# A change to a kernel

A Trainium2 kernel in raw Bass. Each change is traced through the code before it is run; then its result is given, and at the end why.

## The inputs

From the reference program:

~~~python
D_MODEL = 1024
BATCH = 1
SEQ = 256
DEPTH = 2
GRID_W = 64
CTX_LEN = 256
N_MIXERS = 3
EPS = 1e-6
ROPE_BASE = 10000.0
Q_BLOCK = 128
N_MOD = 6
MLA_HEADS = 8
MLA_NOPE = 128
MLA_ROPE = 64
MLA_V = 128
MLA_Q_RANK = 384
MLA_KV_RANK = 256
HG_HEADS = 8
HG_DK = D_MODEL // HG_HEADS
HG_DV = D_MODEL // HG_HEADS
HG_CHUNK = 64
DF_HEADS = 8
DF_DQK = D_MODEL // (2 * DF_HEADS)
DF_DV = 2 * DF_DQK
D_FF = -(-(8 * D_MODEL) // (3 * 256)) * 256
N_MLA = (DEPTH + N_MIXERS - 1) // N_MIXERS
N_HG = (DEPTH + N_MIXERS - 2) // N_MIXERS
N_DF = DEPTH // N_MIXERS
A_HEADS = 8
A_KV_HEADS = 2
A_GROUP = A_HEADS // A_KV_HEADS
A_HEAD_DIM = 64
A_WIDTH = A_HEADS * A_HEAD_DIM
A_KV_WIDTH = A_KV_HEADS * A_HEAD_DIM
A_SCALE = A_HEAD_DIM ** -0.5
ROPE_THETA = 10000.0
ROPE_FREQS = A_HEAD_DIM // 4
B_GROUPS = 4
B_WIDTH = D_MODEL // 2
B_GROUP_DIM = B_WIDTH // B_GROUPS
POOL_WINDOWS = (2, 4, 8, 16)
EVEN_IN = A_WIDTH + 2 * A_KV_WIDTH + B_WIDTH
EVEN_OUT = A_WIDTH + B_WIDTH
C_HEADS = 16
def setup_inputs(seed=0):
    out = dict(first_inputs(seed))
    for name, value in second_inputs(seed + 1).items():
        if name != "x":
            out[name + "_2"] = value
    return out
def setup_inputs(seed=0):
    import zlib
    import numpy as np
    out = dict(_drawn_inputs(seed))
    spreads = {}
    factors = {'norm1_w': 4.713,
     'norm2_w': 5.658,
     'mla_q_norm_w': 8.0,
     'mla_kv_norm_w': 8.0,
     'mla_qn_w': 8.0,
     'mla_qr_w': 8.0,
     'mla_kn_w': 8.0,
     'mla_kr_w': 8.0,
     'hg_o_norm_w': 25.567,
     'a_q_gain_2': 64.0,
     'a_k_gain_2': 63.711,
     'na_rel_bias_2': 27.593,
     'moe_b_group_2': 64.0,
     'moe_b_expert_2': 58.384,
     'ctx_2': 4.573,
     'c_ctx_2': 5.497,
     'ada_b_2': 8.0,
     'norm_mix_g_2': 6.349,
     'norm_ffn_g_2': 8.0,
     'pool_w_2': 4.028,
     'pool_scale_2': 8.0,
     'odd_w_in_2': 3.927,
     'odd_w_out_2': 3.906,
     'moe_w_group_2': 6.681,
     'moe_w_expert_2': 6.608,
     'moe_w1_2': 6.276,
     'moe_w3_2': 5.834,
     'moe_w2_2': 5.814}
    for name, (base, spread) in spreads.items():
        noise = np.random.default_rng([zlib.crc32(name.encode()), seed]).standard_normal(out[name].shape)
        drawn = base * np.exp(spread * noise) if base else spread * noise
        out[name] = jnp.asarray(drawn.astype(out[name].dtype))
    for name, factor in factors.items():
        out[name] = (out[name] * factor).astype(out[name].dtype)
    return out
~~~

## The kernel

This version passes the check below. Parts that the changes do not touch are left out, as marked.

~~~python
import math
from collections import namedtuple
import numpy as np
import concourse.bass as bass
from concourse import mybir
F32 = mybir.dt.float32
I32 = mybir.dt.int32
ALU = mybir.AluOpType
ACT = mybir.ActivationFunctionType
AX = mybir.AxisListType
P = 128
D = 1024
KD = D // P
S = 256
T = 2 * S
NT = T // P
# ... lines 17 to 20 left out
QR, KVR, ROPE = 384, 256, 64
MLA_IN = QR + KVR + ROPE
HD = 64
# ... lines 24 to 26 left out
NG, EPG, DE = 4, 8, 512
NE = NG * EPG
# ... lines 29 to 32 left out
SLOTS = 6
SLOT = 2048
SPOTS = 8
# ... lines 36 to 48 left out
    at, out = 0, {}
# ... lines 50 to 112 left out
class Signal:
    def __init__(self, nc, name):
        self.sem = nc.alloc_semaphore(name)
        self.base = FIRST
    def at(self, n):
        return n + self.base
    def passed(self, n):
        self.base += n
# ... lines 121 to 127 left out
def build(nc, io, out):
    act_, dve_, pe_ = nc.scalar, nc.vector, nc.tensor
# ... lines 130 to 133 left out
    RING = sb("RING", [P, SLOTS, SLOT])
    BIG = sb("BIG", [P, FB * T])
    WORK = sb("WORK", [P, KD * T])
# ... lines 137 to 139 left out
    MODS = sb("MODS", [P, 4, 48, 2])
# ... lines 141 to 149 left out
    def vec(name, a=0, b=None):
        x, y = VEC[name]
        return V[:, x + a:(y if b is None else x + b)]
    IDENT, ONES, PAIR, TURN, TRI = (con(n) for n in ("ident", "ones", "pair", "turn", "tri"))
    COS, SIN = con("cos"), con("sin")
    signals = {}
    def sig(name):
        if name not in signals:
            signals[name] = Signal(nc, name)
        return signals[name]
    loaded = [sig(f"loaded{s}") for s in range(SPOTS)]
    used = [sig(f"used{s}") for s in range(SPOTS)]
# ... lines 162 to 180 left out
    def tile(s, k, n, at=0):
        return RING[:, s, at:at + k * n].rearrange("p (k n) -> p k n", k=k)
    def passed(**counts):
        for name, n in counts.items():
            signals[name].passed(n)
    def half(w):
        return slice(w * S, (w + 1) * S)
    with nc.Block() as block:
        @block.sync
        def _(sp):
            for s in signals.values():
                sp.sem_inc(s.sem, FIRST)
    def ada_of(layer):
        return io["ada_w"][layer] if layer == 0 else io["ada_rows"][layer - 1]
    def ada_bias(layer, at, n):
        x = VEC["ada_b"][0] + 48 * layer
        return V[:, bass.ds(at + x, n)].unsqueeze(2).broadcast_to([P, n, 2])
# ... lines 198 to 207 left out
    def opening(early):
# ... lines 209 to 215 left out
        with nc.Block() as block:
# ... lines 217 to 252 left out
            def _(act):
# ... lines 254 to 256 left out
                for k in range(0, KD, 2):
                    act_.activation(WORK[:, k * T:(k + 1) * T], X[:, k, :], ACT.Square).then_inc(sig("squared").sem, 1)
# ... lines 259 to 269 left out
            def _(dve):
                chain = Chain(dve, sig("dve_step"))
                dve.wait_ge(sig("x_in").sem, sig("x_in").at(32))
                for k in range(1, KD, 2):
                    dve_.tensor_tensor(WORK[:, k * T:(k + 1) * T], X[:, k, :], X[:, k, :], ALU.mult) \
# ... lines 275 to 281 left out
                chain(dve_.tensor_tensor(MODS[:, 0, 0:16, :], PB[:, 5, 0:32].rearrange("p (n w) -> p n w", w=2),
                                         vec("ada_b", 0, 16).unsqueeze(2).broadcast_to([P, 16, 2]), ALU.add))
                for w in range(2):
                    last = dve_.scalar_tensor_tensor(
                        out=GAIN[:, w, :], in0=MODS[:, 0, KD:2 * KD, w], scalar=1.0, in1=vec("norm1", 0, KD),
                        op0=ALU.add, op1=ALU.mult)
# ... lines 288 to 290 left out
                for k in range(KD):
                    last = dve_.tensor_scalar(A[:, k, half(0)], A[:, k, half(0)], GAIN[:, 0, k:k + 1],
                                              piece(0, 0, k, 0), ALU.mult, ALU.add)
                last.then_inc(sig("normed").sem, 1)
        passed(cvec_in=16, consts_in=16, x_in=32, inputs_in=16, silued=1, squared=KD // 2, staged=KD // 2, summed=1,
               rooted=1, chunk_made=4, drained=4, mod_flipped=4, dve_step=2, spread=KD, gained=1, normed=1,
               chunk_in0=32, chunk_in1=32, chunk_in2=32, chunk_in3=32)
    def piece(layer, i, k, w):
        return MODS[:, layer, KD * i + k, w:w + 1]
    def act_roots(act, items, n):
        act.wait_ge(sig("summed").sem, sig("summed").at(n + 1))
        for j, (src, _, _, total, _, width, r) in enumerate(items):
            w = src[0].shape[-1]
            last = act_.activation(ROOT[0:r, j, 0:w], total, ACT.Sqrt, bias=con("eps")[0:r], scale=1.0 / width)
        last.then_inc(sig("rooted").sem, 1)
# ... lines 306 to 312 stand in the diff
        streams = t // S
        n_tiles = 0
        if product:
            weights, nk, src, gate_layer, gate, tp = product
            n_tiles = nk // 2
            pairs = (n_tiles - 2) // 2
            tail = list(range(1 + 2 * pairs, n_tiles))
            final = (n_tiles - 1) % 2
        def sp_part(sp):
            def load(s, i, turn):
                sp.wait_ge(*of(f"used{s}", turn))
                sp.dma_start(RING[:, s, :], weights[i]).then_inc(loaded[s].sem, 16)
            if product:
                with sp.Fori(0, pairs) as i:
                    for j in range(2):
# ... lines 328 to 333 stand in the diff
                free(sp)
            rest(sp)
        def pe_part(pe):
            def multiply(s, i, turn, first):
                pe.wait_ge(*of(f"loaded{s}", 16 * (turn + 1)))
                for r in range(2):
                    for m in range(KD):
                        last = pe_.matmul(PB[:, m, 0:tp], tile(s, 2, D)[:, r, m * P:(m + 1) * P],
                                          src(2 * i + r), start=first and r == 0, stop=False)
                last.then_inc(used[s].sem, 1)
            def add_squares(k):
                if product or k % 2 == 0:
                    pe.wait_ge(*of("squared", k + 1 if product else k // 2 + 1))
                else:
                    pe.wait_ge(*of("staged", k // 2 + 1))
                last = pe_.matmul(PB[:, 0, 0:t], ONES, WORK[:, k * T:k * T + t], start=k == 0, stop=k == KD - 1)
                if k == KD - 1:
                    last.then_inc(sig("summed").sem, 1)
            if product:
                multiply(0, 0, 0, True)
                with pe.Fori(0, pairs) as i:
# ... lines 355 to 359 left out
                pe.wait_ge(*of(f"loaded{final}", 16 * (i // 2 + 1)))
                for m in range(KD):
                    for r in range(2):
                        last = pe_.matmul(PB[:, m, 0:tp], tile(final, 2, D)[:, r, m * P:(m + 1) * P],
# ... lines 364 to 372 left out
        def act_part(act):
            act_.activation(SMALL[:, 639:640], con("eps"), ACT.Sqrt)
            for k in range(0, KD, 1 if product else 2):
                if product:
                    act.wait_ge(*of("added", k + 1))
                act_.activation(WORK[:, k * T:k * T + t], X[:, k, 0:t], ACT.Square).then_inc(sig("squared").sem, 1)
            act.wait_ge(*of("summed", 1))
            act_.activation(ROOT[:, 0, 0:t], PB[:, 0, 0:t], ACT.Sqrt, bias=con("eps"), scale=1.0 / D) \
                .then_inc(sig("rooted").sem, 1)
            for k in range(KD):
                act.wait_ge(*of("spread", k + 1))
                for w in range(streams):
# ... lines 385 to 390 stand in the diff
                        .then_inc(sig("staged").sem, 1)
            for w in range(streams):
                last = dve_.scalar_tensor_tensor(
                    out=GAIN[:, w, :], in0=MODS[:, layer, KD * scale:KD * scale + KD, w], scalar=1.0, in1=gain,
                    op0=ALU.add, op1=ALU.mult)
            last.then_inc(sig("gained").sem, 1)
            if product:
                for m in range(KD):
                    dve.wait_ge(*of("product_made", m + 1))
                    for c in range(tp // S):
                        last = dve_.scalar_tensor_tensor(
                            out=X[:, m, half(c)], in0=PB[:, m, half(c)], scalar=piece(gate_layer, gate, m, c),
                            in1=X[:, m, half(c)], op0=ALU.mult, op1=ALU.add)
                    last.then_inc(sig("added").sem, 1)
            dve.wait_ge(*of("gained", 1))
            dve.wait_ge(*of("rooted", 1))
            dve_.reciprocal(ROOT[:, 0, 0:t], ROOT[:, 0, 0:t]).then_inc(sig("inverted").sem, 1)
            dve.wait_ge(*of("inverted", 1))
            for k in range(KD):
                for w in range(streams):
                    last = dve_.scalar_tensor_tensor(out=A[:, k, half(w)], in0=X[:, k, half(w)], scalar=GAIN[:, w, k:k + 1],
                                                     in1=ROOT[:, 0, half(w)], op0=ALU.mult, op1=ALU.mult)
                last.then_inc(sig("spread").sem, 1)
        def ready(pe, k):
            pe.wait_ge(*of("normed", k + 1))
# ... lines 416 to 421 stand in the diff
            loaded[s].passed(16 * count)
        passed(product_made=KD if product else 0, added=KD if product else 0, squared=KD if product else KD // 2,
# ... lines 424 to 429 stand in the diff
    def feed_free(sides):
        def free(sp):
            for j, side in enumerate(sides):
                for a in range(2):
                    side_tile(sp, 2 + 2 * j + a, side, 0, a)
        return free
    def feed_rest(w13, sides, context=False):
        def rest(sp):
            for s in range(2):
                sp.dma_start(RING[:, s, :], w13[s]).then_inc(loaded[s].sem, 16)
            for c in sorted({side // 2 for side in sides}):
                sp.dma_start(WIDE[:, c].rearrange("p w k -> p (w k)"), io["cwide"][c]).then_inc(sig("wide_in").sem, 16)
            if context:
                sp.dma_start(X[:, :, half(1)], io["ctxT_2"].rearrange("p (k t) -> p k t", k=KD)) \
                    .then_inc(sig("inputs_in").sem, 16)
        return rest
# ... lines 446 to 456 stand in the diff
                def side_loads(share, i):
                    for j, x in share:
                        s = 2 + 2 * j + x
# ... lines 460 to 473 stand in the diff
            def _(pe):
                def turn(i, first):
                    for s in range(2):
                        pe.wait_ge(loaded[s].sem, loaded[s].at(16 * (i + 1)))
                        pe.wait_ge(sig("h_made").sem, sig("h_made").at(2 * i + s - 1))
                        for j in range(2):
                            for k in range(KD):
                                if first and s + j == 0:
                                    join.ready(pe, k)
                                last = pe_.matmul(PB[:, 2 * s + j, 0:t], tile(s, KD, P, j * KD * P)[:, k, :],
                                                  A[:, k, 0:t], start=k == 0, stop=k == KD - 1)
                        last.then_inc(used[s].sem, 1)
                join.pe(pe)
                turn(0, True)
                with pe.Fori(1, turns) as i:
                    turn(i, False)
            @block.scalar
            def _(act):
                join.act(act)
                act.wait_ge(sig("wide_in").sem, sig("wide_in").at(16 * len(pairs)))
                for c in pairs:
                    act_.activation(WIDE[:, c], WIDE[:, c], ACT.Silu).then_inc(sig("wide_silued").sem, 1)
                with act.Fori(0, turns) as i:
                    for s in range(2):
                        act.wait_ge(used[s].sem, used[s].at(i + 1))
                        act.wait_ge(sig("h_made").sem, sig("h_made").at(2 * i + s - 1))
# ... lines 500 to 540 stand in the diff
            loaded[s].passed(16 * turns)
        passed(silu_made=FB, h_made=FB, inputs_in=16 if context else 0)
        return w2, FB, lambda i: hidden[:, i, 0:t], layer, 5, t
    PR, PT = ([w[:, i * NT * T:(i + 1) * NT * T].rearrange("p (a b) -> p a b", a=NT) for w in (WORK, MORE)]
              for i in range(2))
    OT = BIG[:, 0:KD * T].rearrange("p (k t) -> p k t", t=T)
    OWN = BIG[:, KD * T:FB * T]
    PEAK, SHARE = [SMALL[:, 0:8], SMALL[:, 16:24]], [SMALL[:, 8:16], SMALL[:, 24:32]]
    def own(at, k, n=T):
# ... lines 550 to 557 left out
    def pe_scores(pe, n, tiles, pairs, b):
        for t in range(tiles):
            k0 = first_key(t)
            for j, (q, k) in enumerate(pairs):
                last = pe_.matmul(PB[:, tiles * b + t, k0:T], q[:, t * P:(t + 1) * P], k[:, k0:T],
                                  start=j == 0, stop=j == len(pairs) - 1)
# ... lines 564 to 592 left out
    def act_exps(act, n, tiles, scale, scores, b):
        act.wait_ge(sig("peaked").sem, sig("peaked").at(n + 1))
        for t in range(tiles):
            last = act_.activation(PR[b][:, t, first_key(t):T], scores(t, b), ACT.Exp, bias=PEAK[b][:, 4 + t:5 + t],
                                   scale=scale, accum_out=SHARE[b][:, t:t + 1])
# ... lines 598 to 619 left out
    def mla(gate_layer):
        scale = 1.0 / math.sqrt(P + ROPE)
# ... lines 622 to 637 left out
        LSUM, LROOT = (SMALL[:, 32 + 12 * i:44 + 12 * i].rearrange("p (t j) -> p t j", t=NT) for i in range(2))
        HSUM, HROOT = (SMALL[:, 64 + 32 * i:96 + 32 * i].rearrange("p (b j) -> p b j", b=2) for i in range(2))
        ROPES = SMALL[:, 384:384 + 4 * ROPE].rearrange("p (a t q) -> p a t q", a=2, t=2)
        HEAD_PEAK, HEAD_SHARE = (SMALL[:, 128 + 32 * i:160 + 32 * i].rearrange("p (b j) -> p b j", b=2) for i in range(2))
# ... lines 642 to 656 left out
        with nc.Block() as block:
            @block.sync
            def _(sp):
# ... lines 660 to 662 left out
                sp.dma_start(RING[:, 5, :], ada_of(0)[5, 0]).then_inc(loaded[5].sem, 16)
                sp.wait_ge(sig("unit_made").sem, sig("unit_made").at(4 * NT))
                for a in range(2):
                    sp.dma_start(RING[:, 3 + a, :], ada_of(0)[4, a]).then_inc(loaded[3 + a].sem, 16)
                sp.wait_ge(sig("unit_made").sem, sig("unit_made").at(8 * NT))
                sp.dma_start(RING[:, 2, :], ada_of(0)[5, 1]).then_inc(loaded[2].sem, 16)
                sp.dma_start(RING[:, 0, :], io["mla_w_o"][0]).then_inc(loaded[0].sem, 16)
                for h in range(2, HEADS):
                    for a in range(2):
                        s = side_spot(h, a)
                        sp.wait_ge(used[s].sem, used[s].at(h // 2))
                        sp.dma_start(RING[:, s, :], ada_of(0)[4 + h, a]).then_inc(loaded[s].sem, 16)
                sp.wait_ge(sig("late_in").sem, sig("late_in").at(16))
            @block.tensor
            def _(pe):
# ... lines 678 to 762 left out
                def side_products(h):
                    if h:
                        pe.wait_ge(sig("mod_added").sem, sig("mod_added").at(h))
                    for a in range(2):
# ... lines 767 to 769 left out
                        last.then_inc(used[s].sem, 1)
# ... lines 771 to 783 left out
            def _(act):
# ... lines 785 to 790 left out
                for t in range(NT):
                    act.wait_ge(sig("latent_made").sem, sig("latent_made").at(t + 1))
                    for j, (a, b) in enumerate(latents):
                        last = act_.activation(LSQ[:, a:b], latent(t)[:, a:b], ACT.Square, scale=float(b - a) ** -0.5,
                                               accum_out=LSUM[:, t, j:j + 1])
# ... lines 796 to 802 left out
                def unit_out(u):
                    g, t, bank = u // NT, u % NT, 4 * (u % 2)
                    heads = slice(4 * g, 4 * g + 4)
                    for n, (dst, gain) in enumerate(((KNT[:, heads, own_rows(t)], vec("mla_kn")),
# ... lines 807 to 810 left out
                        act_.activation(dst, PB[:, bank + 1 + n, 0:blocks * P].rearrange("p (h n) -> p h n", h=blocks),
                                        ACT.Copy, scale=gain).then_inc(sig("unit_copied").sem, 1)
                for u in range(units):
# ... lines 814 to 818 left out
                    act_.activation(SQ[:, b, 0:2 * T], PBF[:, (bank + 1) * T:(bank + 3) * T], ACT.Square,
                                    scale=float(P) ** -0.5)
                    act.wait_ge(sig("unit_made").sem, sig("unit_made").at(4 * u + 4))
                    act_.activation(SQ[:, b, 2 * T:2 * T + S], PB[:, bank + 3, 0:S], ACT.Square,
                                    scale=float(ROPE) ** -0.5).then_inc(sig("unit_squared").sem, 1)
# ... lines 824 to 829 left out
                for h in range(HEADS):
                    bank, b = 3 * (h % 2), h % 2
                    act.wait_ge(sig("peaked").sem, sig("peaked").at(2 * h + 1))
                    for t in range(2):
                        last = act_.activation(PRB[b][:, t, :], PB[:, bank + t, :], ACT.Exp, bias=HEAD_PEAK[:, b, 4 + t:5 + t],
                                               scale=scale, accum_out=HEAD_SHARE[:, b, t:t + 1])
                    last.then_inc(sig("exped").sem, 1)
                    act.wait_ge(sig("peaked").sem, sig("peaked").at(2 * h + 2))
                    for t in range(2):
                        c = slice(t * S, (t + 1) * S)
                        last = act_.activation(PRB[b][:, 2, c], PB[:, bank + 2, c], ACT.Exp,
                                               bias=HEAD_PEAK[:, b, 6 + t:7 + t], scale=scale,
                                               accum_out=HEAD_SHARE[:, b, 2 + t:3 + t])
# ... lines 843 to 848 left out
                    act.wait_ge(used[s].sem, used[s].at(h // 2 + 1))
# ... lines 850 to 853 left out
            def _(dve):
# ... lines 855 to 881 left out
                for u in range(units):
# ... lines 883 to 885 left out
                    dve_.tensor_reduce(HSUM[:, b, 8:12], SQ[:, b, 2 * T:2 * T + S].rearrange("p (h n) -> p h n", n=ROPE),
                                       AX.X, ALU.add).then_inc(sig("unit_summed").sem, 1)
# ... lines 888 to 896 left out
                    shares = HROOT[:, b, 8:12].unsqueeze(2).broadcast_to([P, 4, ROPE])
# ... lines 898 to 920 left out
                for h in range(HEADS):
# ... lines 922 to 928 left out
                    if h:
                        dve.wait_ge(sig("mod_flipped").sem, sig("mod_flipped").at(h))
                        dve_.tensor_tensor(MODS[:, 0, 12 + 4 * h:16 + 4 * h, :], PB[:, 7, 0:8].rearrange("p (n w) -> p n w", w=2),
                                           ada_bias(0, 12 + 4 * h, 4), ALU.add).then_inc(sig("mod_added").sem, 1)
# ... lines 933 to 941 left out
                dve_.tensor_tensor(MODS[:, 0, 44:48, :], PB[:, 7, 0:8].rearrange("p (n w) -> p n w", w=2),
                                   ada_bias(0, 44, 4), ALU.add).then_inc(sig("mod_added").sem, 1)
# ... lines 944 to 950 left out
        passed(latent_made=NT, latent_squared=NT, latent_rooted=NT, latent_normed=NT, latent_flipped=NT, latent_copied=NT,
# ... lines 952 to 954 left out
               mod_added=n, dve_step=steps, late_in=16)
        return io["mla_w_o"], KD, lambda i: OT[:, i, :], gate_layer, 2, T
    EVEN_ROWS = MORE[:, 0:2 * 640].rearrange("p (i n) -> p i n", i=2)
    def even_free(sp):
        for s in (2, 3, 4):
            sp.dma_start(RING[:, s, :], io["even_w_in_2"][s]).then_inc(loaded[s].sem, 16)
        sp.dma_start(EVEN_ROWS.rearrange("p i n -> p (i n)"), io["even_rows"]).then_inc(sig("gains_in").sem, 16)
        sp.dma_start(SIL[:].rearrange("p a b -> p (a b)")[:, 0:4 * P], io["pool_w_2"]).then_inc(sig("bias_in").sem, 16)
    def even_rest(sp):
        for s in range(2):
            sp.dma_start(RING[:, s, :], io["even_w_in_2"][s]).then_inc(loaded[s].sem, 16)
    def even_mixer(join, layer):
        QK = 2 * S + P
        KG, VB, QT, U, MIX = own(0, 2), own(2 * T, NT, P), own(3 * T, 4), own(7 * T, NT), own(11 * T, 1)
        scale, heads = float(HD) ** -0.5, 8
# ... lines 970 to 972 left out
        SUM, ROOTS = (SMALL[:, 32 * i:32 * i + 32].rearrange("p (b j) -> p b j", b=2) for i in range(2))
        HEAD_PEAK, HEAD_SHARE = (SMALL[:, 128 + 32 * i:160 + 32 * i].rearrange("p (b j) -> p b j", b=2) for i in range(2))
# ... lines 975 to 986 left out
        with nc.Block() as block:
            @block.sync
            def _(sp):
                join.sp(sp)
                sp.wait_ge(sig("row_made").sem, sig("row_made").at(3 * NT))
                sp.dma_start(RING[:, 0, :], io["even_w_out_2"][0]).then_inc(loaded[0].sem, 16)
            @block.tensor
            def _(pe):
# ... lines 995 to 1055 left out
                def mix(g):
# ... lines 1057 to 1078 left out
            def _(act):
# ... lines 1080 to 1086 left out
                for t in range(NT):
# ... lines 1088 to 1095 left out
                    act_.activation(SQ[:, 0:T], PB[:, bank, :], ACT.Square, scale=float(HD) ** -0.5) \
# ... lines 1097 to 1103 left out
                for h in range(heads):
                    bank, b, r = 3 * (h % 2), h % 2, slice((h % 2) * HD, (h % 2 + 1) * HD)
                    for j in range(2):
                        act.wait_ge(sig("peaked").sem, sig("peaked").at(2 * h + j + 1))
                        for t in range(2):
                            x = slice(t * T, (t + 1) * T) if j == 0 else slice(2 * T + t * S, 2 * T + (t + 1) * S)
                            i = 2 * j + t
                            last = act_.activation(PRB[b][:, x], PBF[:, bank * T + x.start:bank * T + x.stop], ACT.Exp,
                                                   bias=HEAD_PEAK[:, b, 4 + i:5 + i], scale=scale,
                                                   accum_out=HEAD_SHARE[:, b, i:i + 1])
# ... lines 1114 to 1119 left out
                        act_.activation(PTB[b][:, x:y], PBF[:, bank * T + x:bank * T + y], ACT.Copy) \
                            .then_inc(sig("turned").sem, 1)
                    if h % 2:
                        g = h // 2
                        act.wait_ge(sig("projected").sem, sig("projected").at(g + 1))
                        act_.activation(OT[:, 4 + g, :], PB[:, 7, :], ACT.Copy, scale=vec("pool", g, g + 1)) \
                            .then_inc(sig("mixed").sem, 1)
                    act.wait_ge(sig("weighted").sem, sig("weighted").at(h + 1))
                    act_.activation(OT[r, h // 2, :], PB[r, 6, :], ACT.Copy).then_inc(sig("carried").sem, 1)
            @block.vector
            def _(dve):
                chain = Chain(dve, sig("dve_step"))
                dve.wait_ge(sig("gains_in").sem, sig("gains_in").at(16))
                for t in range(2):
                    for dst, gains, table in ((COSG, 0, cos_rows), (SING, 1, sin_rows)):
                        last = dve_.tensor_tensor(by_head(dst[:, t, :]), by_head(EVEN_ROWS[:, gains, :]),
                                                  table[:, t, :].unsqueeze(1).broadcast_to([P, 10, HD]), ALU.mult)
                chain(last)
                join.dve(dve)
                for t in range(NT):
                    bank, b = 4 * (t % 2), t % 2
                    dve.wait_ge(sig("row_squared").sem, sig("row_squared").at(t + 1))
                    dve_.tensor_reduce(SUM[:, b, 0:10], by_head(SQ), AX.X, ALU.add).then_inc(sig("row_summed").sem, 1)
                    dve.wait_ge(sig("row_rooted").sem, sig("row_rooted").at(t + 1))
                    chain(dve_.reciprocal(ROOTS[:, b, 0:10], ROOTS[:, b, 0:10]))
                    shares = ROOTS[:, b, 0:10].unsqueeze(2).broadcast_to([P, 10, HD])
                    dve_.tensor_tensor(by_head(HN[:, 0:T]), by_head(PB[:, bank, :]), shares[:, 0:8], ALU.mult)
                    chain(dve_.tensor_tensor(by_head(HN[:, T:QK]), by_head(PB[:, bank + 1, 0:P]), shares[:, 8:10], ALU.mult))
                    if t < 2:
                        x, y, op = H1, H2, ALU.add
# ... lines 1150 to 1161 left out
                for h in range(heads):
                    bank, b = 3 * (h % 2), h % 2
                    for j in range(2):
# ... lines 1165 to 1167 left out
                        dve_.tensor_scalar(HEAD_PEAK[:, b, 4 + 2 * j:6 + 2 * j], HEAD_PEAK[:, b, 2 * j:2 * j + 2], scale, None,
# ... lines 1169 to 1181 left out
        passed(row_made=3 * NT, row_kept=NT, row_squared=NT, row_summed=NT, row_rooted=NT, row_normed=NT, row_flipped=NT,
               row_copied=NT, gains_in=16, bias_in=16, pooled=4, pool_copied=4, projected=4, mixed=4, scored=2 * n, peaked=2 * n,
               exped=2 * n, shared=2 * n, flipped=2 * n, turned=2 * n, weighted=n, carried=n,
               dve_step=1 + 2 * NT + 2 + 4 * heads)
        return io["even_w_out_2"], KD, lambda i: OT[:, i, :], layer, 2, T
    def odd_early(sp):
        sp.dma_start(RING[:, 0, :], io["odd_w_in_2"][0, :, 0:2 * D]).then_inc(loaded[0].sem, 16)
        sp.dma_start(RING[:, 1, 0:D], io["odd_w_in_2"][0, :, 2 * D:3 * D]).then_inc(loaded[1].sem, 16)
    def odd_mixer(join, layer):
        QB, KB, VB, SC, BI = own(0, 1, S), own(S, 1), own(S + T, NT, P), own(S + 2 * T, 4), own(S + 6 * T, 4)
        w_in = io["odd_w_in_2"]
        scale = float(HD) ** -0.5
# ... lines 1194 to 1198 left out
        with nc.Block() as block:
            @block.sync
            def _(sp):
                join.sp(sp)
                sp.dma_start(BI[:, :, 0:S], bias[0]).then_inc(sig("bias_in").sem, 16)
                with sp.Fori(1, KD) as m:
                    sp.wait_ge(used[0].sem, used[0].at(m))
                    sp.dma_start(RING[:, 0, :], w_in[m, :, 0:2 * D]).then_inc(loaded[0].sem, 16)
                    sp.wait_ge(used[1].sem, used[1].at(m))
                    sp.dma_start(RING[:, 1, 0:D], w_in[m, :, 2 * D:3 * D]).then_inc(loaded[1].sem, 16)
# ... lines 1209 to 1212 left out
            def _(pe):
                def project(m, first):
# ... lines 1215 to 1222 left out
                    last.then_inc(used[0].sem, 1)
# ... lines 1224 to 1228 left out
                    last.then_inc(used[1].sem, 1)
# ... lines 1230 to 1246 left out
            def _(act):
                join.act(act)
                with act.Fori(0, KD) as m:
                    act.wait_ge(used[0].sem, used[0].at(m + 1))
                    act_.activation(QB, PB[:, 4, 0:S], ACT.Copy)
                    act_.activation(KB, PB[:, 5, :], ACT.Copy)
                    act.wait_ge(used[1].sem, used[1].at(m + 1))
# ... lines 1254 to 1288 left out
        passed(biased=2 * KD, bias_in=16 * KD, staged=KD, act_step=2 * KD, dve_step=each * KD,
               **{n: 2 * KD for n in ATTEND})
# ... lines 1291 to 1296 left out
    def hgrn2_head(h):
        def loads(sp):
            for part, (a, b) in enumerate(HEAD_PARTS):
                sp.dma_start(head_part(h, part), io["hg_w_in"][h, :, a:b]).then_inc(loaded[3 * h + part].sem, 16)
        return loads
    def hgrn2(join, layer):
# ... lines 1303 to 1325 left out
        OSUM, OROOT = SMALL[:, 128:130], SMALL[:, 160:162]
# ... lines 1327 to 1349 left out
        with nc.Block() as block:
            @block.sync
            def _(sp):
                join.sp(sp)
                for h in range(2, HEADS):
                    for part, (a, b) in enumerate(HEAD_PARTS):
                        s = 3 * (h % 2) + part
                        sp.wait_ge(used[s].sem, used[s].at(h // 2))
                        sp.dma_start(head_part(h, part), io["hg_w_in"][h, :, a:b]).then_inc(loaded[s].sem, 16)
                sp.wait_ge(used[0].sem, used[0].at(HEADS // 2))
                sp.dma_start(RING[:, 0, :], io["hg_w_o"][0]).then_inc(loaded[0].sem, 16)
            @block.tensor
            def _(pe):
# ... lines 1363 to 1367 left out
                def release_part(h, part, last):
                    last.then_inc(used[3 * (h % 2) + part].sem, 1)
# ... lines 1370 to 1494 left out
            def _(act):
# ... lines 1496 to 1498 left out
                act_.activation(SMALL[:, 2 * KD:4 * KD], LBD, ACT.Sigmoid, scale=-1.0).then_inc(sig("staged").sem, 1)
                def gate(h):
                    par = h % 2
                    act.wait_ge(used[3 * par].sem, used[3 * par].at(h // 2 + 1))
# ... lines 1503 to 1519 left out
                def value(h):
                    s = 3 * (h % 2) + 2
                    act.wait_ge(used[s].sem, used[s].at(h // 2 + 1))
# ... lines 1523 to 1525 left out
                def out_squares(h):
                    act.wait_ge(sig("summed_up").sem, sig("summed_up").at(h + 1))
                    for a in range(2):
                        last = act_.activation(EX[:, 1, a, 0:P], PB[:, 7, a * P:(a + 1) * P], ACT.Square, scale=float(P) ** -0.5,
                                               accum_out=OSUM[:, a:a + 1])
# ... lines 1531 to 1533 left out
                def out(h):
                    act.wait_ge(sig("out_flipped").sem, sig("out_flipped").at(h + 1))
                    act_.activation(OTH[:, h, :], PB[:, 7, S:T], ACT.Copy, scale=vec("hg_o")).then_inc(sig("out_copied").sem, 1)
# ... lines 1537 to 1662 left out
        passed(act_step=1, staged=1, bounded=1, forgot=n, gated=n, logged=n, q_made=n, queried=n, valued=n, scanned=2 * n,
               exped=2 * n, levelled=2 * n, level_exped=2 * n, decayed=2 * n, read_in=2 * n, levels_ready=2 * n,
               kx_flipped=n, kx_copied=n, state_made=n, state_copied=n, products=2 * n, masked=2 * n, attended=2 * n,
               cross_made=2 * n, cross_copied=2 * n, summed_up=n, out_squared=n, out_rooted=n, out_normed=n,
               out_flipped=n, out_copied=n, dve_step=n + 1)
# ... lines 1668 to 1673 left out
    def experts(join, layer, moe, t):
# ... lines 1675 to 1690 left out
        free = [2 * NT * P]
# ... lines 1692 to 1703 left out
        WIDE, MEM, WT, RK = small(nt, NG, EPG), small(nt, NG, EPG), small(nt, NG, EPG), small(nt, NE + 4)
# ... lines 1705 to 1709 left out
        pairs = NE // 2
        turns = pairs // 2
# ... lines 1712 to 1723 left out
        with nc.Block() as block:
# ... lines 1725 to 1733 left out
            def _(sp):
# ... lines 1735 to 1737 left out
                with sp.Fori(0, every) as r:
                    with sp.Fori(0, turns) as i:
                        for e in range(4):
                            for part in range(PARTS):
                                s, lap = spot(e, part)
                                sp.wait_ge(used[s].sem, used[s].at(laps * (turns * r + i) + lap))
# ... lines 1744 to 1748 left out
            def _(pe):
# ... lines 1750 to 1781 left out
                def hidden(turn, n, g, e, b):
                    pe.wait_ge(sig("expert_h").sem, sig("expert_h").at(n))
                    for k in range(KD):
                        if e % 2 == 0 and k % 4 == 0:
                            pe.wait_ge(sig("xg_copied").sem, sig("xg_copied").at(2 * g + k // 4 + 1))
                        for m in range(2):
# ... lines 1788 to 1792 left out
                            if k % 4 == 3:
                                last.then_inc(used[s].sem, 1)
# ... lines 1795 to 1799 left out
                def outputs(turn, n, e):
                    pe.wait_ge(sig("h_copied").sem, sig("h_copied").at(n + 1))
                    pe.wait_ge(sig("y_copied").sem, sig("y_copied").at(n))
                    for k in range(4):
# ... lines 1804 to 1809 left out
                        if k % 2:
                            last.then_inc(used[s].sem, 1)
# ... lines 1812 to 1844 left out
            def _(act):
# ... lines 1846 to 1858 left out
                def silu(turn, e):
                    s, lap = spot(e, 3)
                    act.wait_ge(used[s].sem, used[s].at(laps * turn + lap + 1))
# ... lines 1862 to 1866 left out
                def y_out(turn, b, e):
                    s, lap = spot(e, 5)
                    act.wait_ge(used[s].sem, used[s].at(laps * turn + lap + 1))
# ... lines 1870 to 1891 left out
            def _(dve):
# ... lines 1893 to 1953 left out
                def add(g, k):
# ... lines 1955 to 1965 left out
                with dve.Fori(0, every) as r:
# ... lines 1967 to 1983 left out
                    dve.wait_ge(sig("picked").sem, sig("picked").at(pairs * r + pairs + 2))
                    dve.wait_ge(sig("weighed").sem, sig("weighed").at(pairs * r + pairs))
                    dve_.tensor_scalar(RK, RK, -float(CAP), None, ALU.add).then_inc(sig("rank_in").sem, 1)
# ... lines 1987 to 1989 left out
        passed(bias_in=16, projected=1, token_flipped=nt, token_copied=nt, routed=1, ranked=1, peaked=1,
               group_exped=1, second_in=1, second_exped=1, dve_step=router_steps, rounds_in=1, cleared=2)
# ... lines 1992 to 1995 left out
        with nc.Block() as block:
            @block.sync
            def _(sp):
                for s in counted:
                    sp.sem_clear(s.sem)
                    sp.sem_inc(s.sem, FIRST)
        for s in counted:
            s.base = FIRST
    def final_norm():
        with nc.Block() as block:
# ... lines 2006 to 2013 left out
            def _(act):
                act_.activation(SMALL[:, 639:640], con("eps"), ACT.Sqrt)
                for k in range(0, KD, 2):
                    act_.activation(WORK[:, k * T:k * T + S], X[:, k, 0:S], ACT.Square).then_inc(sig("squared").sem, 1)
                act.wait_ge(sig("summed").sem, sig("summed").at(1))
                act_.activation(ROOT[:, 0, 0:S], PB[:, 0, 0:S], ACT.Sqrt, bias=con("eps"), scale=1.0 / D) \
                    .then_inc(sig("rooted").sem, 1)
            @block.tensor
            def _(pe):
                for k in range(KD):
# ... lines 2024 to 2027 left out
                    last = pe_.matmul(PB[:, 0, 0:S], ONES, WORK[:, k * T:k * T + S], start=k == 0, stop=k == KD - 1)
                last.then_inc(sig("summed").sem, 1)
            @block.vector
            def _(dve):
                for k in range(1, KD, 2):
                    dve_.tensor_tensor(WORK[:, k * T:k * T + S], X[:, k, 0:S], X[:, k, 0:S], ALU.mult) \
# ... lines 2034 to 2037 left out
                for k in range(KD):
                    dve_.scalar_tensor_tensor(out=A[:, k, 0:S], in0=X[:, k, 0:S], scalar=vec("final", k, k + 1),
                                              in1=ROOT[:, 0, 0:S], op0=ALU.mult, op1=ALU.mult).then_inc(sig("spread").sem, 1)
        passed(squared=KD // 2, staged=KD // 2, summed=1, rooted=1, inverted=1, spread=KD, stored=16 * KD // 2)
    def nothing(sp):
        pass
    w13, w2 = io["ffn_w13"], io["ffn_w2"]
    opening(mla_early)
# ... lines 2046 to 2055 stand in the diff
    final_norm()
def experts_laid_out(i):
    w = np.empty((2, NE, PARTS, P, SLOT), np.float32)
    for m, name in enumerate(("moe_w1_2", "moe_w3_2")):
        cut = i[name].reshape(2, NE, 2, 4, P, DE).transpose(0, 1, 2, 4, 3, 5)
        w[:, :, m:4:2] = cut.reshape(2, NE, 2, P, SLOT)
    cut = i["moe_w2_2"].reshape(2, NE, 2, 2, P, D).transpose(0, 1, 2, 4, 3, 5)
    w[:, :, 4:6] = cut.reshape(2, NE, 2, P, SLOT)
    return w
def layouts(i):
# ... lines 2066 to 2073 left out
    def modulators(a):
        return np.stack([[[rows(w[h * DE:(h + 1) * DE, c:c + T]) for h in range(2)] for c in range(0, 6 * D, T)]
# ... lines 2076 to 2080 left out
    vecs = {
        "norm1": blocks(i["norm1_w"]), "norm2": blocks(i["norm2_w"]), "mla_q": blocks(i["mla_q_norm_w"]),
        "mla_kv": blocks(i["mla_kv_norm_w"]), "mla_qn": blocks(i["mla_qn_w"]), "mla_qr": twice(i["mla_qr_w"]),
        "mla_kn": blocks(i["mla_kn_w"]), "mla_kr": twice(i["mla_kr_w"]), "hg_o": blocks(i["hg_o_norm_w"]),
        "hg_lb": blocks(i["hg_lb_logits"]), "mix": blocks(i["norm_mix_g_2"]), "ffn": blocks(i["norm_ffn_g_2"]),
# ... lines 2086 to 2142 left out
~~~

## The check

Each version is built for the chip and then run in the instruction-level simulator with its race detector on. The run must end, and the outputs must be finite and agree with the reference within bounds. A version can fail by a data race, a semaphore race, a deadlock, NaN or inf, wrong values, a read of memory that it has not written, or a refusal by the build. The simulator fills memory that was never written with NaN and refuses most reads of bytes that still belong to an earlier tile.

## Change 1, to the kernel above

~~~diff
--- before.py
+++ after.py
@@ -306,7 +306,31 @@
     def first_rows(sp, w, before):
         sp.wait_ge(used[0].sem, used[0].at(before))
         sp.dma_start(RING[:, 0, :], w[0]).then_inc(loaded[0].sem, 16)
-    def boundary(product, gain, layer, shift, scale, t, free, rest):
+    def side_shares(sides):
+        spots = [(j, x) for j in range(len(sides)) for x in range(2)]
+        return spots[:len(sides)], spots[len(sides):]
+    def side_dots(dve, of, sides, share, i, chunk):
+        dots = 8 * len(sides)
+        for j, x in share:
+            s, side = 2 + 2 * j + x, sides[j]
+            dve.wait_ge(*of(f"loaded{s}", 16 * (i + 1)))
+            if x == 0:
+                dve.wait_ge(*of("mod_added", len(sides) * (i - 1) + j + 1))
+            for b in range(2):
+                for w in range(2):
+                    n = 8 * j + 4 * x + 2 * b + w
+                    dve.wait_ge(*of("dotted", dots * i + n - 3))
+                    dve_.scalar_tensor_tensor(
+                        out=JUNK[:, n % 4, :], in0=RING[:, s, b * D:(b + 1) * D], scalar=1.0,
+                        in1=WIDE[:, side // 2, w, :], op0=ALU.mult, op1=ALU.mult,
+                        accum_out=DOTS[:, j, n % 8:n % 8 + 1]).then_inc(sig("dotted").sem, 1)
+            dve.wait_ge(*of("dotted", dots * i + n + 1))
+            dve.sem_inc(used[s].sem, 1)
+            if x == 1:
+                dve_.tensor_tensor(MODS[:, side, bass.ds(4 * chunk, 4), :],
+                                   DOTS[:, j, :].rearrange("p (n w) -> p n w", w=2),
+                                   ada_bias(side, 4 * chunk, 4), ALU.add).then_inc(sig("mod_added").sem, 1)
+    def boundary(product, gain, layer, shift, scale, t, free, rest, sides=()):
         at = {name: signal.base for name, signal in signals.items()}
         def of(name, n):
             return signals[name].sem, at[name] + n
@@ -328,6 +352,8 @@
                         load((1 + j) % 2, 2 * i + 1 + j, i + (1 + j) // 2)
                 for i in tail:
                     load(i % 2, i, i // 2)
+                for s in range(2, 2 + 2 * len(sides)):
+                    sp.wait_ge(*of(f"used{s}", 1))
                 free(sp)
                 sp.wait_ge(*of("product_made", KD))
             else:
@@ -385,6 +411,8 @@
                     last = act_.activation(A[:, k, half(w)], A[:, k, half(w)], ACT.Identity, bias=piece(layer, shift, k, w))
                 last.then_inc(sig("normed").sem, 1)
         def dve_part(dve):
+            for share in side_shares(sides):
+                side_dots(dve, of, sides, share, 0, 11)
             if not product:
                 for k in range(1, KD, 2):
                     dve_.tensor_tensor(WORK[:, k * T:k * T + t], X[:, k, 0:t], X[:, k, 0:t], ALU.mult) \
@@ -416,6 +444,10 @@
         def multiplied(eng):
             if product:
                 eng.wait_ge(*of("product_made", KD))
+        for s in range(2, 2 + 2 * len(sides)):
+            used[s].passed(1)
+            loaded[s].passed(16)
+        passed(mod_added=len(sides), dotted=8 * len(sides))
         for s in range(2 if product else 0):
             count = (n_tiles + 1 - s) // 2
             used[s].passed(count - (s == final))
@@ -424,6 +456,7 @@
                staged=0 if product else KD // 2, summed=1, rooted=1, gained=1, inverted=1, spread=KD, normed=KD)
         return Boundary(sp_part, pe_part, act_part, dve_part, ready, multiplied)
     WIDE = MORE[:].rearrange("p (c w k) -> p c w k", c=2, w=2)
+    JUNK = WORK[:].rearrange("p (b k) -> p b k", k=D)
     DOTS = SMALL[:, 0:16].rearrange("p (j n) -> p j n", j=2)
     def side_tile(sp, s, side, i, a):
         sp.dma_start(RING[:, s, :], ada_of(side)[i, a]).then_inc(loaded[s].sem, 16)
@@ -446,11 +479,10 @@
     def feed_forward(join, w13, w2, layer, t, context=False, sides=()):
         hidden = BIG[:, 0:FB * T].rearrange("p (n t) -> p n t", t=T)
         turns = FB // 2
-        n_sides, dots = len(sides), 8 * len(sides)
-        spots = [(j, x) for j in range(n_sides) for x in range(2)]
-        shares = spots[:n_sides], spots[n_sides:]
+        n_sides, shares = len(sides), side_shares(sides)
         pairs = sorted({side // 2 for side in sides})
-        JUNK = WORK[:].rearrange("p (b k) -> p b k", k=D)
+        def of(name, n):
+            return signals[name].sem, signals[name].at(n)
         with nc.Block() as block:
             @block.sync
             def _(sp):
@@ -460,14 +492,14 @@
                         sp.wait_ge(used[s].sem, used[s].at(i))
                         side_tile(sp, s, sides[j], i, x)
                 join.sp(sp)
-                for share in shares:
-                    side_loads(share, 1)
                 with sp.Fori(1, turns) as i:
                     for s in range(2):
                         sp.wait_ge(used[s].sem, used[s].at(i))
                         sp.dma_start(RING[:, s, :], w13[2 * i + s]).then_inc(loaded[s].sem, 16)
-                        side_loads(shares[s], i + 1)
+                        side_loads(shares[s], i)
                 first_rows(sp, w2, turns)
+                for share in shares:
+                    side_loads(share, turns)
                 if context:
                     sp.wait_ge(sig("inputs_in").sem, sig("inputs_in").at(16))
             @block.tensor
@@ -500,41 +532,18 @@
                         act_.activation(SIL[:, s, 0:t], PB[:, 2 * s, 0:t], ACT.Silu).then_inc(sig("silu_made").sem, 1)
             @block.vector
             def _(dve):
-                def side_dots(share, i):
-                    for j, x in share:
-                        s, side = 2 + 2 * j + x, sides[j]
-                        dve.wait_ge(loaded[s].sem, loaded[s].at(16 * (i + 1)))
-                        if x == 0:
-                            dve.wait_ge(sig("mod_added").sem, sig("mod_added").at(n_sides * (i - 1) + j + 1))
-                        for b in range(2):
-                            for w in range(2):
-                                n = 8 * j + 4 * x + 2 * b + w
-                                dve.wait_ge(sig("dotted").sem, sig("dotted").at(dots * i + n - 3))
-                                last = dve_.scalar_tensor_tensor(
-                                    out=JUNK[:, n % 4, :], in0=RING[:, s, b * D:(b + 1) * D], scalar=1.0,
-                                    in1=WIDE[:, side // 2, w, :], op0=ALU.mult, op1=ALU.mult,
-                                    accum_out=DOTS[:, j, n % 8:n % 8 + 1])
-                                last.then_inc(sig("dotted").sem, 1)
-                        dve.wait_ge(sig("dotted").sem, sig("dotted").at(dots * i + n + 1))
-                        dve.sem_inc(used[s].sem, 1)
-                        if x == 1:
-                            dve_.tensor_tensor(MODS[:, side, bass.ds(4 * i, 4), :],
-                                               DOTS[:, j, :].rearrange("p (n w) -> p n w", w=2),
-                                               ada_bias(side, 4 * i, 4), ALU.add).then_inc(sig("mod_added").sem, 1)
                 join.dve(dve)
                 dve.wait_ge(sig("wide_silued").sem, sig("wide_silued").at(len(pairs)))
-                for share in shares:
-                    side_dots(share, 0)
                 with dve.Fori(0, turns) as i:
                     for s in range(2):
-                        side_dots(shares[s], i + 1)
+                        side_dots(dve, of, sides, shares[s], i, i)
                         dve.wait_ge(sig("silu_made").sem, sig("silu_made").at(2 * i + s + 1))
                         dve_.tensor_tensor(hidden[:, 2 * i + s, 0:t], PB[:, 2 * s + 1, 0:t], SIL[:, s, 0:t],
                                            ALU.mult).then_inc(sig("h_made").sem, 1)
         for s in range(2, 2 + 2 * n_sides):
-            used[s].passed(turns + 1)
-            loaded[s].passed(16 * (turns + 1))
-        passed(mod_added=n_sides * (turns + 1), dotted=dots * (turns + 1), wide_in=16 * len(pairs),
+            used[s].passed(turns)
+            loaded[s].passed(16 * turns)
+        passed(mod_added=n_sides * turns, dotted=8 * n_sides * turns, wide_in=16 * len(pairs),
                wide_silued=len(pairs))
         for s in range(2):
             used[s].passed(turns)
@@ -2046,10 +2055,11 @@
     product = mla(0)
     product = feed_forward(boundary(product, vec("norm2", 0, KD), 0, 3, 4, T, feed_free((1, 2)), feed_rest(w13[0], (1, 2))),
                            w13[0], w2[0], 0, T, sides=(1, 2))
-    product = hgrn2(boundary(product, vec("norm1", KD, 2 * KD), 1, 0, 1, T, hgrn2_head(1), hgrn2_head(0)), 1)
+    product = hgrn2(boundary(product, vec("norm1", KD, 2 * KD), 1, 0, 1, T, hgrn2_head(1), hgrn2_head(0),
+                              (1, 2)), 1)
     product = feed_forward(boundary(product, vec("norm2", KD, 2 * KD), 1, 3, 4, S, feed_free((3,)),
                                     feed_rest(w13[1], (3,), True)), w13[1], w2[1], 1, S, True, sides=(3,))
-    product = even_mixer(boundary(product, vec("mix", 0, KD), 2, 0, 1, T, even_free, even_rest), 2)
+    product = even_mixer(boundary(product, vec("mix", 0, KD), 2, 0, 1, T, even_free, even_rest, (3,)), 2)
     experts(boundary(product, vec("ffn", 0, KD), 2, 3, 4, T, nothing, experts_early(0)), 2, 0, T)
     product = odd_mixer(boundary(None, vec("mix", KD, 2 * KD), 3, 0, 1, T, nothing, odd_early), 3)
     experts(boundary(product, vec("ffn", KD, 2 * KD), 3, 3, 4, S, nothing, experts_early(1)), 3, 1, S)
~~~

### Trace

1. Hunks in order.
- `side_shares` and `side_dots` become common functions. They touch RING spots 2 to 5, WIDE (MORE), JUNK (WORK), DOTS (SMALL 0:16), MODS, and `loaded`, `used`, `dotted`, `mod_added`.
- `boundary` takes `sides`.
- `sp_part` waits for `used{s}` at 1 for spots 2 and up before `free(sp)`.
- `dve_part` begins with `side_dots(..., 0, 11)`.
- The boundary's bookkeeping adds 1 to `used`, 16 to `loaded`, `len(sides)` to `mod_added` and `8*len(sides)` to `dotted`.
- JUNK moves to build level.
- The `feed_forward` loads shift by one turn, and chunk `turns` is loaded after `first_rows`.
- The vector loop handles chunk i in turn i, and the totals drop by one chunk.
- The hgrn2 boundary gets `(1, 2)` and the even boundary gets `(3,)`.

2. Chunk coverage. D_FF is 2816, so FB = 22 and turns = 11. The modulator has 6*1024/512 = 12 chunks.
- `feed_free` loads chunk 0, `sp.Fori(1, turns)` loads 1 to 10, and the added `side_loads(share, turns)` loads 11.
- The vector loop uses chunks 0 to 10 and the next boundary uses chunk 11, so every chunk is made once.
- MODS columns 44:48 come last. They belong to index 5, the gate, and the hgrn2 boundary reads indices 0 and 1 of layer 1 (columns 0 to 15). Those were written in turns 0 to 3.

3. Counts for the first feed_forward. Take bases as zero and spot 2.
- Turn i=0: the vector engine waits for `loaded2` at 16 (chunk 0), then increments `used2` to 1. Sync at i=1 waits for `used2` at 1 and loads chunk 1.
- Turn i=5: the wait is for 96, and sync waited for 5 before that load.
- Turn i=10: the wait is for 176, and `used2` reaches 11. Sync then waits for 11 and loads chunk 11, bringing `loaded2` to 192.
- `passed` gives 11 and 176. In the boundary `of("loaded2", 16)` is therefore 192, and its increment makes `used2` 12. The added `passed(1)` and `passed(16)` agree.

4. Are the negative targets sound in the boundary? With i=0 and two sides, `len(sides) * (i - 1) + j + 1` is -1 for j=0, meaning that side 1's chunk 10 sum has been written. For j=1 it is 0. `dots * i + n - 3` at n=0 is -3, so the dot that last wrote JUNK[0] has finished. For one side the mod_added target is 0. These carry on the previous block's sequence correctly, because `at` is captured after that block's `passed`.

5. Could `signals[name]` miss a key where `sig` created one? The first block raises every member of `signals` by FIRST, and a signal created later would have a base with no such increment. The waits of the earlier passing code on `dotted` with base FIRST therefore need it declared before that block. The new lookups and `passed(dotted=0)` find it.

6. Does JUNK collide with the squares in WORK? JUNK covers WORK 0:4096, which is all of it. `act_part` squares after `added` at k+1. The vector engine raises `added` only after `side_dots`, and each spot ends with `dve.wait_ge(*of("dotted", dots * i + n + 1))`, so the JUNK writes have completed. The product's matmuls read `hidden`, which is BIG. For these pairs that closes it.

7. Do loads overwrite RING or WIDE early? In hgrn2's boundary `free` loads head 1 under spots 3 to 5, after `used2` to `used5` have each reached 1. `rest` loads spots 0 to 2 later still. In the even boundary `even_free` overwrites spots 2 to 4 and MORE 0:1280. Side 3 reads WIDE c=1, which is MORE 2048:4096, and `used2` and `used3` are raised only after its dots complete. The buffers are protected from these loads.

8. Can hgrn2's new sync wait be met? The vector engine needs only `loaded2` to `loaded5`, issued at the end of the preceding feed_forward. No printed hgrn2 line puts a wait ahead of `join.dve`; that prelude is left out, as is the place where LBD in SMALL is written relative to DOTS. Nothing printed blocks there.

9. The same question for `even_mixer`. Its vector program starts with:
`dve.wait_ge(sig("gains_in").sem, sig("gains_in").at(16))`
It then computes COSG and SING, runs `chain(last)`, and only after that reaches `join.dve(dve)`. The new `side_dots` is inside `join.dve`. Who raises `gains_in`? `even_free` does, in the DMA into EVEN_ROWS with `.then_inc(sig("gains_in").sem, 16)`. The even bookkeeping has `gains_in=16`, so the wait needs precisely this DMA.

10. Sync's order in the even block: `join.sp(sp)` first feeds the product weights and the tail, then runs
`for s in range(2, 2 + 2 * len(sides)): sp.wait_ge(*of(f"used{s}", 1))`
and only then `free(sp)`. With `sides=(3,)` this waits for `used2` and `used3` at base + 1. The feed_forward raised each 11 times and `passed(turns)` put the base exactly there. The twelfth increment is `dve.sem_inc(used[s].sem, 1)` in the boundary's `side_dots`. Could anything else raise it? The boundary's PE code raises `used[s]` for product spots 0 and 1 only, and the even mixer's projections of spots 2 to 4 would need `loaded` increments that `even_free` has yet to issue.

11. This closes a cycle. The vector engine waits for `gains_in`, which sync issues after `used2` and `used3`; those need the vector engine past its `gains_in` wait. Before the change sync reached `even_free` with no dependence on the vector engine's side work, so the early wait was satisfiable. The cycle does not depend on timing.

12. Would work on another engine release it? PE can start the product and ACT can raise `product_made`, but neither raises `gains_in`. The tail loads precede the sync wait, so they do not help either. The next boundaries (experts, odd) have empty `sides`, but they are never reached.

13. Weighing. The chunk arithmetic, the carried counters, JUNK in WORK and the loads over WIDE all close. The hgrn2 boundary looks able to run, apart from its unseen prelude. The even boundary has a certain two-engine cycle between `gains_in` and `used2`/`used3`, so the forecast is a hang there.

Verdict before the run: it deadlocks (chance of passing: 3 in 100).

### Result

The version deadlocked.

~~~text
DeadlockException: Deadlock detected!
simulate(): machine quiescent with 56 timeline(s) still parked — deadlock:
  core 0 I-5414: parked on SemWait { wait: SyncWait { sync_type: semaphore, id: 110, ant_name: Some("used2"), wait_mode: sem_ge_imm, wait_value: Some(40), wait_reg: None }, receive_overhead_ns: 0 }
  core 0 I-5560: parked on SemWait { wait: SyncWait { sync_type: semaphore, id: 120, ant_name: Some("squared"), wait_mode: sem_ge_imm, wait_value: Some(37), wait_reg: None }, receive_overhead_ns: 29 }
  core 0 I-5975: parked on SemWait { wait: SyncWait { sync_type: semaphore, id: 175, ant_name: Some("added"), wait_mode: sem_ge_imm, wait_value: Some(33), wait_reg: None }, receive_overhead_ns: 8 }
[cut]
~~~

## Trying a fix

Steps 9 to 11 found it: sync's park on `used2` at 40 is step 10's wait, and `squared` 37 and `added` 33 trail it; the cut hides `gains_in`. The table work must follow `side_dots` yet precede the norm, keeping its old order against later writes.

~~~diff
--- before.py
+++ after.py
@@ -411,7 +411,9 @@
                     last = act_.activation(A[:, k, half(w)], A[:, k, half(w)], ACT.Identity, bias=piece(layer, shift, k, w))
                 last.then_inc(sig("normed").sem, 1)
-        def dve_part(dve):
+        def dve_part(dve, after_sides=None):
             for share in side_shares(sides):
                 side_dots(dve, of, sides, share, 0, 11)
+            if after_sides:
+                after_sides()
             if not product:
                 for k in range(1, KD, 2):
@@ -1139,11 +1141,12 @@
             def _(dve):
                 chain = Chain(dve, sig("dve_step"))
-                dve.wait_ge(sig("gains_in").sem, sig("gains_in").at(16))
-                for t in range(2):
-                    for dst, gains, table in ((COSG, 0, cos_rows), (SING, 1, sin_rows)):
-                        last = dve_.tensor_tensor(by_head(dst[:, t, :]), by_head(EVEN_ROWS[:, gains, :]),
-                                                  table[:, t, :].unsqueeze(1).broadcast_to([P, 10, HD]), ALU.mult)
-                chain(last)
-                join.dve(dve)
+                def gain_tables():
+                    dve.wait_ge(sig("gains_in").sem, sig("gains_in").at(16))
+                    for t in range(2):
+                        for dst, gains, table in ((COSG, 0, cos_rows), (SING, 1, sin_rows)):
+                            last = dve_.tensor_tensor(by_head(dst[:, t, :]), by_head(EVEN_ROWS[:, gains, :]),
+                                                      table[:, t, :].unsqueeze(1).broadcast_to([P, 10, HD]), ALU.mult)
+                    chain(last)
+                join.dve(dve, gain_tables)
                 for t in range(NT):
                     bank, b = 4 * (t % 2), t % 2
~~~

The vector engine now raises `used2` and `used3` before it waits for `gains_in`, so sync can reach `even_free`. The tables still finish before the norm, and no count changes. COSG and SING have left-out places; if they lie over WIDE, the side dots now finish first. What remains is a fault the hang hid, such as the hgrn2 use of SMALL beside DOTS, whose lines are left out. A pass is likely. Chance of passing: 85 in 100.

The patched version passed the check.

The run confirms that the cycle is gone and that `hgrn2` runs beside DOTS; the patched version was not run on a chip. This is a cure. "must [...] yet precede the norm" is too strong: that half guards against left-out lines, a guess. By the printed lines, the tables could also follow the whole of `join.dve(dve)`.

## Why change 1 failed

The rule: a wait can be met only if its increment does not depend on work behind that same wait. Before the change `free(sp)` depended on no vector work, so `gains_in` could be awaited ahead of `join.dve`. The cycle needs no particular timing, and the Trainium skill's "Debugging Trainium Hangs" names unsatisfiable semaphore waits as a cause, so a chip would hang too (not run).

The trace in hindsight. The trace's forecast was right. Steps 9 to 11 decided it.

Step 12 is false in "ACT can raise `product_made`": the printed `act_part` raises only `squared`, `rooted` and `normed`. The raise of `product_made` is in none of the printed lines, likely in the left-out end of `pe_part`. The conclusion stands, since neither engine raises `gains_in`.

Step 5 inferred the declaration of `dotted` from left-out lines, and step 8 left hgrn2's prelude open. The patched version leaves both places as they were: its new argument to `dve_part` is passed by `even_mixer` alone. Its pass settles them for the check. No second fault showed.

To carry over. When a shared prologue gains a wait on another engine's work, check in every caller what that other engine waits for before it enters the prologue, and whether the increment it needs comes from an instruction behind the new wait, such as a DMA that sync has yet to issue.
